# A change to a kernel

A Trainium2 kernel in raw Bass. Each change is traced through the code before it is run; then its result is given, and at the end why.

## The inputs

From the reference program:

~~~python
D_MODEL = 1024
BATCH = 1
SEQ = 256
DEPTH = 2
GRID_W = 64
CTX_LEN = 256
NORM_EPS = 1e-6
ROPE_BASE = 10000.0
DEEPNORM_ALPHA = (2.0 * DEPTH) ** 0.25
DEEPNORM_BETA = (8.0 * DEPTH) ** -0.25
MLA_HEADS = 8
MLA_Q_LORA = 256
MLA_KV_LORA = 128
MLA_NOPE = 64
MLA_ROPE = 32
MLA_V = 64
MLA_SCALE = (MLA_NOPE + MLA_ROPE) ** -0.5
DN_HEADS = 8
DN_HEAD_DIM = 64
DN_WIDTH = DN_HEADS * DN_HEAD_DIM
DN_CONV = 5
DN_CHUNK = 64
GQA_HEADS = 8
GQA_KV_HEADS = 2
GQA_GROUP = GQA_HEADS // GQA_KV_HEADS
GQA_HEAD_DIM = 64
GQA_SCALE = GQA_HEAD_DIM ** -0.5
WINDOW = 128
Q_BLOCK = 128
N_EXPERTS = 64
TOP_K = 8
N_GROUPS = 8
TOPK_GROUPS = 4
EXPERT_DIM = 256
SHARED_DIM = 256
ROUTED_SCALE = 2.5
EXPERT_BLOCK = 128
IN_SIZES = (MLA_Q_LORA, MLA_KV_LORA, MLA_ROPE,
            3 * DN_WIDTH, 2 * DN_HEADS, 2 * DN_HEADS, DN_WIDTH,
            GQA_HEADS * GQA_HEAD_DIM, GQA_KV_HEADS * GQA_HEAD_DIM, GQA_KV_HEADS * GQA_HEAD_DIM,
            3 * D_MODEL)
D_IN = sum(IN_SIZES)
~~~

The reference program's inputs, by name, type and shape:

~~~text
x: float32 [1, 256, 1024]
c: float32 [1, 1024]
ctx: float32 [1, 256, 1024]
c_ctx: float32 [1024]
w_ada: float32 [2, 1024, 6144]
b_ada: float32 [2, 6144]
w_in: float32 [2, 1024, 6336]
mla_q_norm: float32 [2, 256]
mla_kv_norm: float32 [2, 128]
w_uq: float32 [2, 256, 768]
w_ukv: float32 [2, 128, 1024]
dn_conv: float32 [2, 5, 1536]
dn_a_log: float32 [2, 2, 8]
dn_dt_bias: float32 [2, 2, 8]
dn_norm: float32 [2, 64]
gqa_sink: float32 [2, 8]
w_o_mla: float32 [2, 512, 1024]
w_o_dn: float32 [2, 512, 1024]
w_o_gqa: float32 [2, 512, 1024]
w_out: float32 [2, 1024, 1024]
ln1_g: float32 [2, 1024]
ln1_b: float32 [2, 1024]
w_router: float32 [2, 1024, 64]
router_bias: float32 [2, 64]
w_exp_gate: float32 [2, 64, 1024, 256]
w_exp_up: float32 [2, 64, 1024, 256]
w_exp_down: float32 [2, 64, 256, 1024]
w_sh_gate: float32 [2, 1024, 256]
w_sh_up: float32 [2, 1024, 256]
w_sh_down: float32 [2, 256, 1024]
ln2_g: float32 [2, 1024]
ln2_b: float32 [2, 1024]
~~~

## The kernel

This version passes the check below. Parts that the changes do not touch are left out, as marked.

~~~python
from contextlib import ExitStack
import numpy as np
import concourse.bass as bass
from concourse import mybir
F32 = mybir.dt.float32
I32 = mybir.dt.int32
ALU = mybir.AluOpType
ACT = mybir.ActivationFunctionType
AX = mybir.AxisListType
P = 128
D = 1024
KT = D // P
DEPTH = 2
SEG = 256
T = 2 * SEG
NT = T // P
# ... lines 17 to 30 left out
NE, TOPK, NG, TOPG = 64, 8, 8, 4
FE = 256
# ... lines 33 to 38 left out
FAR = 1 << 14
# ... lines 40 to 73 left out
        for f, nm in ((np.cos, "cos"), (np.sin, "sin")):
# ... lines 75 to 96 left out
        self.eng, self.sem, self.n = eng, sem, 0
    def add(self, ins):
        ins.then_inc(self.sem, 1)
        self.n += 1
    def sync(self):
        self.eng.wait_ge(self.sem, self.n)
    def run(self, ins):
        self.add(ins)
        self.sync()
def trunk(nc, a, out, depth=DEPTH):
    with ExitStack() as ctx:
# ... lines 108 to 111 left out
        def sem(name):
            if name not in taken:
                taken[name] = shared[len(taken)]
            return taken[name]
        def own_sem(name):
            return ctx.enter_context(nc.semaphore(name))
        X = sb("X", [P, NT, D])
        UT = sb("UT", [P, KT, T])
        CB = sb("CB", [P, NCONST])
        BIG = sb("BIG", [P, 27904 + 3 * 4096])
# ... lines 122 to 130 left out
        PS = ctx.enter_context(nc.psum_tensor("PS", [P, 8, 512], F32))
# ... lines 132 to 135 left out
        def cst(name):
            o, n = CAT[name]
            return CB[:, o:o + n]
        ident = cst("ident")
        def ar(off, *dims):
            n = int(np.prod(dims))
            v = AR[:, off:off + n]
            if len(dims) == 1:
                return v
            names = "abcde"[:len(dims)]
            return v.rearrange(f"p ({' '.join(names)}) -> p {' '.join(names)}", **{c: k for c, k in zip(names[1:], dims[1:])})
# ... lines 147 to 155 left out
        s_dve = own_sem("s_dve_chain")
# ... lines 157 to 227 left out
        def stage_mod():
            s_c, s_cs, s_ps, s_ev, s_st = (sem(f"s_mod_{x}") for x in ("c", "cs", "ps", "ev", "st"))
# ... lines 230 to 261 left out
        def stage_u(l, t0):
            nm = "s_u0_"
            s_m, s_u, s_tp, s_te, s_t1 = (sem(nm + x) for x in ("m", "u", "tp", "te", "t1"))
            mb, u, tmp = ar(B0 + 10240, 2, 2, D), ar(B0, 2, D), ar(B0 + 2048, 2, D)
            tiles = list(range(t0, NT))
# ... lines 267 to 338 left out
        O_MLA, O_GQA, _ = OT
# ... lines 340 to 344 left out
        def stage_mla(l, t0):
            s_g, s_ms, s_rt, s_cn, s_tp, s_te, s_pj, s_pe_, s_rq, s_kk, s_hp, s_he = (
# ... lines 347 to 491 left out
        def stage_attend(l, gqa, t0):
            nm = f"s_at{int(gqa)}_"
            s_sc, s_mx, s_ex, s_es, s_p, s_t, s_pt, s_pv, s_o = (sem(nm + x) for x in ("sc", "mx", "ex", "es", "p", "t", "pt", "pv", "o"))
# ... lines 495 to 513 left out
            def pe(e):
                def scores(s):
                    t, hp = steps[s]
# ... lines 517 to 544 left out
                def values(s):
                    t, hp = steps[s]
# ... lines 547 to 573 left out
            def act(e, ch):
                for s in range(n + late + 1):
# ... lines 576 to 596 left out
                    if p >= 0:
                        t, hp = steps[p]
                        e.wait_ge(s_pv, 2 * p + 2)
                        e.activation(dst[:, hp, t * P:(t + 1) * P], PS[:, 6, 0:P], ACT.Copy).then_inc(s_o, 1)
# ... lines 601 to 604 left out
            def sp_after(e):
                if l == 0 and gqa:
                    e.wait_ge(s_ae, len(ADA_LATER))
                    for part in parts:
                        ada_store(e, *part, s_ab)
                    e.wait_ge(s_ab, 96 * len(parts))
            def dve(e, ch):
                if gqa:
                    ch.run(e.tensor_scalar(nsink, sink, -1.0, None, ALU.mult))
                for s in range(n + 1):
                    if s < n:
                        t, hp = steps[s]
                        nk = keys(s)
                        for j in range(2):
                            i = 2 * s + j
                            e.wait_ge(s_sc, i + 1)
# ... lines 621 to 625 left out
                        if gqa:
                            ch.sync()
                            ch.run(e.tensor_tensor(pair(nmx, s), pair(nmx, s), nsink[:, 2 * hp:2 * hp + 2], ALU.min))
                            e.tensor_tensor(pair(ds, s), pair(nmx, s), sink[:, 2 * hp:2 * hp + 2], ALU.add).then_inc(s_mx, 1)
# ... lines 630 to 669 left out
        def stage_dn_prep(l, t0):
            nm = f"s_dp_"
            s_w, s_zp, s_xc, s_cv, s_sl, s_tp, s_te, s_cw, s_ab, s_sq, s_ss, s_rt, s_sc, s_nrm, s_nrp, s_qp, s_qe, s_g, s_gp, s_ga, s_gb, s_gz, s_rv, s_bg, s_dz, s_m, s_cd, s_df, s_e = (
                sem(nm + x) for x in ("w", "zp", "xc", "cv", "sl", "tp", "te", "cw", "ab", "sq", "ss", "rt", "sc", "nrm", "nrp", "qp", "qe", "g", "gp", "ga", "gb", "gz", "rv", "bg", "dz", "m", "cd", "df", "e"))
# ... lines 674 to 685 left out
            def act(e, ch):
# ... lines 687 to 699 left out
                def scalars():
                    e.wait_ge(s_gp, 1)
# ... lines 702 to 725 left out
                for m in range(12 + 2):
                    if m >= 2:
                        i = m - 2
                        e.wait_ge(s_tp, i + 1)
                        e.activation(DT[:, :, i * P:(i + 1) * P], PS[:, 2 + i % 2, :].rearrange("p (t c) -> p t c", t=NT), ACT.Copy).then_inc(s_te, 1)
# ... lines 731 to 744 left out
                    if m == 12:
                        for i in range(2 * NT):
# ... lines 747 to 749 left out
                            e.activation(dst[:, :, t * P:(t + 1) * P], PS[:, 4 + i % 2, :].rearrange("p (j q) -> p j q", j=4), ACT.Copy).then_inc(s_qe, 1)
                    if 1 <= m <= 12:
                        i = m - 1
                        e.wait_ge(s_cv, i + 1)
                        e.activation(YC[:, i % 2], YC[:, i % 2], ACT.Silu).then_inc(s_sl, 1)
                    if m < 12:
# ... lines 756 to 760 left out
                        e.activation(XC[:, m % 2, :, 2:2 + SEG], PS[:, m % 2, :].rearrange("p (s n) -> p s n", s=2), ACT.Copy).then_inc(s_xc, 1)
            def dve(e, ch):
# ... lines 763 to 792 left out
                def sums(t):
                    e.wait_ge(s_sq, t + 1)
                    e.tensor_reduce(ss[:, t, :], sq[:, t % 2, :].rearrange("p (h n) -> p h n", n=HD), AX.X, ALU.add).then_inc(s_ss, 1)
                def norms():
# ... lines 797 to 799 left out
                    e.sem_inc(s_sc, 1)
# ... lines 801 to 833 left out
            def pe(e):
# ... lines 835 to 840 left out
                def scalars():
# ... lines 842 to 848 left out
                    x.then_inc(s_gp, 1)
                def decays():
                    e.wait_ge(s_m, 1)
# ... lines 852 to 894 left out
            def pool(e, ch):
                e.wait_ge(s_zp, 4)
                e.wait_ge(s_g, 2)
                tri = cst("tri").rearrange("p (a b n) -> p a b n", a=1, b=1).broadcast_to([P, 2, 4, CH])
                for u in range(2):
                    m = e.tensor_tensor(DD[:, :, u], per_parity(g2[:, u, 0]), tri, ALU.mult)
                m.then_inc(s_m, 1)
                eye = cst("eye").rearrange("p (o a w) -> p o a w", o=1, w=2)
                ch.run(e.tensor_copy(odd(W0), eye[:, :, :, 1].broadcast_to([P, 2 * H, CH // 2])))
                e.wait_ge(s_bg, 1)
                for to, of in ((begs, beg), (egcs, egc)):
                    for d in range(2):
                        ch.run(e.tensor_copy(to[half(0), :, d], of[half(0), d]))
                        ch.run(e.tensor_copy(to[half(1), :, d], of[half(1), 1 - d]))
                e.wait_ge(s_dz, 1)
                for u in range(2):
                    e.wait_ge(s_e, u + 1)
                    ch.add(e.tensor_tensor(A0[:, :, u], DD[:, :, u], per_parity(beta[:, u, 0]), ALU.mult))
                ch.sync()
                first = cst("nlvl0").rearrange("p (o n) -> p o n", o=1).broadcast_to([P, 2 * H, CH // 2])
                e.tensor_tensor(even(W0), even(A0), first, ALU.mult)
                e.wait_ge(s_sc, 1)
                for t in range(2, NT):
                    qk = DT[:, t, 0:D].rearrange("p (h n) -> p h n", n=HD)
                    e.tensor_tensor(qk, qk, ss[:, t, :].rearrange("p (h o) -> p h o", o=1).broadcast_to([P, 16, HD]), ALU.mult).then_inc(s_nrp, 1)
# ... lines 920 to 924 left out
        def stage_dn_scan(l, t0):
            nm = f"s_ds_"
            (s_m, s_gc, s_df, s_e, s_fa, s_fm, s_dt, s_kk, s_kq, s_qk, s_a, s_n, s_n0, s_jm, s_vk, s_vb, s_kg, s_tk, s_tq,
             s_ws, s_t, s_wt, s_vn, s_kv, s_o1, s_o2, s_S, s_od, s_S2) = (sem(nm + x) for x in (
                 "m", "gc", "df", "e", "fa", "fm", "dt", "kk", "kq", "qk", "a", "n", "n0", "jm", "vk", "vb", "kg", "tk", "tq",
                 "ws", "t", "wt", "vn", "kv", "o1", "o2", "S", "od", "S2"))
            s_r, s_tr, s_tc, s_x, s_xm, s_y = ([sem(f"{nm}{x}{g}") for g in range(2)] for x in ("r", "tr", "tc", "x", "xm", "y"))
# ... lines 932 to 949 left out
            TT = spare(1024, 2, 2, 4, CH)
# ... lines 951 to 993 left out
            def pe(e):
                rev, blk = cst("rev"), cst("blk")
                quads = [(u, c, c if u == 0 else 1 - c) for u in range(2) for c in range(2)]
                def decays(s):
                    e.wait_ge(s_m, s + 1)
# ... lines 999 to 1043 left out
                def level_y(s, v, g):
                    e.wait_ge(s_xm[g], 5 * s + v)
                    e.wait_ge(s_tc[g], 5 * s + v)
                    W = W0 if v == 1 else TT
# ... lines 1048 to 1139 left out
            def act(e, ch):
# ... lines 1141 to 1157 left out
                def other_half(s, v):
                    for g in range(2):
# ... lines 1160 to 1165 left out
                        W = W0 if v == 1 else TT
# ... lines 1167 to 1169 left out
                def v_new(s, k):
                    e.wait_ge(s_wt, 2 * s + k + 1)
                    e.activation(VN, steps(0), ACT.Copy).then_inc(s_vn, 1)
                e.sem_inc(s_e, 2)
                turned_keys(0)
                for s in range(n):
# ... lines 1176 to 1187 left out
                    e.activation(VK.rearrange("p t h n -> p t (h n)"), PS[:, RT:RT + 2, :], ACT.Copy).then_inc(s_vk, 1)
# ... lines 1189 to 1197 left out
            def dve(e, ch):
# ... lines 1199 to 1202 left out
                def gram_tiles(s):
# ... lines 1204 to 1213 left out
                    e.tensor_tensor(w, w, over_heads(first(cst("eye"), 0).rearrange("p a b -> p (a b)"), 2 * H), ALU.add).then_inc(s_n0, 1)
# ... lines 1215 to 1220 left out
                def level_xm(s, v, g):
                    e.wait_ge(s_x[g], 5 * s + v)
                    e.tensor_tensor(flat(XM[:, g]), of_set(XY[g], 0), over_heads(cst(f"lvl{v}")), ALU.mult).then_inc(s_xm[g], 1)
# ... lines 1224 to 1299 left out
            def pool(e, ch):
                def decay_columns(s):
                    for u in range(2):
                        m = e.tensor_tensor(DD[:, :, u], per_parity(g2[:, u, s]), cst("tri").rearrange("p (a b n) -> p a b n", a=1, b=1).broadcast_to([P, 2, 4, CH]), ALU.mult)
                    m.then_inc(s_m, 1)
# ... lines 1305 to 1307 left out
                def first_factors(s):
# ... lines 1309 to 1312 left out
                    e.tensor_tensor(firsts(every(W0), 0), firsts(every(A[s % 2]), 0), over_heads(cst("nlvl0"), 2 * H), ALU.mult).then_inc(s_fm, 1)
                def query_factors(s):
                    if s in outs:
                        if s - 2 in outs:
                            e.wait_ge(s_o2, 4 * (s - 1 - outs[0]))
                        e.tensor_tensor(every(QKD[s % 2]), every(DD), over_heads(cst("tri"), 2 * H), ALU.mult).then_inc(s_dt, 1)
# ... lines 1319 to 1336 left out
                e.sem_inc(s_m, 1)
# ... lines 1338 to 1360 left out
        def stage_dn_out(l, t0):
            s_nw, s_sum, s_sq, s_ss, s_rt, s_z, s_o, s_tp, s_te = (sem(f"s_do_{x}") for x in ("nw", "sum", "sq", "ss", "rt", "z", "o", "tp", "te"))
# ... lines 1363 to 1367 left out
            tiles = range(t0, NT)
            nt = len(tiles)
            def act(e, ch):
                e.dma_start(nw, a["dn_norm"][l:l + 1, :].broadcast_to([P, HD])).then_inc(s_nw, 16)
                e.activation(zs[:, t0:NT], DZ[:, t0:NT], ACT.Silu).then_inc(s_z, 1)
# ... lines 1373 to 1378 left out
                for i, t in enumerate(tiles):
                    e.wait_ge(s_tp, i + 1)
                    e.activation(O_DN[:, :, t * P:(t + 1) * P], PS[:, 4 + i % 2, :].rearrange("p (j q) -> p j q", j=4), ACT.Copy).then_inc(s_te, 1)
# ... lines 1382 to 1430 left out
        def stage_merge(l, t0):
            nm = f"s_mg_"
            s_gp, s_sg, s_op, s_tm, s_mt, s_ld, s_yp, s_ye, s_var, s_std, s_nx, s_next, s_t1, s_u, s_tp, s_te = (
                sem(nm + x) for x in ("gp", "sg", "op", "tm", "mt", "ld", "yp", "ye", "var", "std", "nx", "next", "t1", "u", "tp", "te"))
            s_ud = [sem(f"{nm}ud{i}") for i in range(2)]
# ... lines 1436 to 1443 left out
            tiles = range(t0, NT)
            nt = len(tiles)
            src = (O_MLA, O_DN, O_GQA)
            def pe(e):
                for b in range(3):
                    for mt in range(KT):
# ... lines 1450 to 1453 left out
                        if i >= 2:
                            e.wait_ge(s_sg, i - 1)
                        for k in range(KT):
                            m = e.matmul(PS[:, i % 2, n0:T], w[:, k, (mt % 4) * P:(mt % 4 + 1) * P], UT[:, k, n0:T], start=k == 0, stop=k == KT - 1)
                        m.then_inc(s_gp, 1)
                        if mt % 4 == 3:
                            e.wait_ge(s_gp, i + 1)
# ... lines 1461 to 1476 left out
                for ti in range(nt + 1):
                    if ti < nt:
                        t = tiles[ti]
                        for c in range(2):
# ... lines 1481 to 1483 left out
                            if i >= 4:
                                e.wait_ge(s_ye, i - 3)
                            for k in range(KT):
                                m = e.matmul(PS[:, 4 + i % 4, :], MT[:, k, t * P:(t + 1) * P], w[c][:, k, :], start=k == 0, stop=k == KT - 1)
                            m.then_inc(s_yp, 1)
                    if ti == nt:
                        e.wait_ge(s_yp, 2 * nt)
# ... lines 1491 to 1502 left out
            def act(e, ch):
# ... lines 1504 to 1506 left out
                for i in range(3 * KT):
                    e.wait_ge(s_gp, i + 1)
                    if i >= KT:
                        e.wait_ge(s_tm, i - KT + 1)
                    e.activation(SGb[:, i % KT, n0:T], PS[:, i % 2, n0:T], ACT.Sigmoid).then_inc(s_sg, 1)
                e.wait_ge(s_op, 3 * KT)
                modulation(e, l, (3, 4), mb, s_next, range(t0 // 2, 2))
                for i, t in enumerate(tiles):
# ... lines 1515 to 1517 left out
                    for g in range(2):
                        e.wait_ge(s_tp, 2 * i + g + 1)
                        e.activation(UT[:, 4 * g:4 * g + 4, t * P:(t + 1) * P],
                                     PS[:, (2 * i + g) % 4, :].rearrange("p (k q) -> p k q", k=4), ACT.Copy).then_inc(s_te, 1)
                for q in range(2):
                    e.wait_ge(s_ud[q], 8 * nt)
            def dve(e, ch):
                for i in range(3 * KT):
                    mt = i % KT
                    e.wait_ge(s_op, i + 1)
                    e.wait_ge(s_sg, i + 1)
# ... lines 1529 to 1531 left out
                    e.tensor_tensor(o, SGb[:, mt, n0:T], PS[:, 2 + i % 2, n0:T], ALU.mult).then_inc(s_tm, 1)
                e.wait_ge(s_ld, 64 if t0 == 0 else 48)
                e.wait_ge(s_next, 64 if t0 == 0 else 32)
                for ti, t in enumerate(tiles):
                    for c in range(2):
                        i = 2 * ti + c
                        e.wait_ge(s_yp, i + 1)
                        o = slice(c * 512, (c + 1) * 512)
                        e.tensor_tensor(ty[:, i % 2, :], PS[:, 4 + i % 4, :], GM[:, t // 2, 0, o], ALU.mult).then_inc(s_ye, 1)
                        e.wait_ge(s_ye, i + 1)
# ... lines 1542 to 1546 left out
                    e.wait_ge(s_t1, ti + 1)
                    if ti >= 2:
                        e.wait_ge(s_tp, 2 * (ti - 1))
                        e.wait_ge(s_ud[ti % 2], 16 * (ti // 2))
                    e.tensor_tensor(u[:, ti % 2, :], tmp[:, ti % 2, :], mb[:, t // 2, 0, :], ALU.add).then_inc(s_u, 1)
            def pool(e, ch):
                for i in range(KT, 3 * KT):
                    e.wait_ge(s_tm, i + 1)
                    if i >= 2 * KT:
                        e.wait_ge(s_mt, i - 2 * KT + 1)
                    mt = i % KT
                    e.tensor_tensor(MT[:, mt, n0:T], MT[:, mt, n0:T], TM[:, i % 2, n0:T], ALU.add).then_inc(s_mt, 1)
            return dict(act=act, pe=pe, dve=dve, pool=pool)
        FS = ar(0, NT, D)
        R0 = 4096
        DEST = ar(R0, NT, NE)
        RV = ar(R0 + 256, NT, NE)
        WK = sm(1000, TOPK, NT)
        M0 = R0 + 512
        XG = ar(M0, 2, 512)
# ... lines 1567 to 1574 stand in the diff
            SC, SEL, MK, W, EQ, CUM, RM, TMP = (ar(Q0 + 256 * i, NT, NE) for i in range(8))
            PR = ar(Q0 + 2048, NT, NG, NG)
            PE_ = ar(Q0 + 2304, NT, NG, NG)
            M8 = ar(Q0 + 2560, NT, NG, 8)
            BIAS = ar(Q0 + 2816, NE)
            CNT, NBK, CB_, T64 = (ar(Q0 + 2880 + 64 * i, NE) for i in range(4))
# ... lines 1581 to 1586 stand in the diff
            be, over, v1, v2, CATOT = (sm(268 + i, 1) for i in range(5))
            NA, CA = (ar(Q0 + 4736 + 64 * i, NE) for i in range(2))
            PLA, PLB = (ar(Q0 + 4864 + 80 * i, NBASE) for i in range(2))
            def tb(v, n):
                return v.rearrange("p (o n) -> p o n", o=1).broadcast_to([P, nt, n])
            def act(e, ch):
                e.dma_start(BIAS, a["router_bias"][l:l + 1, :].broadcast_to([P, NE])).then_inc(s_b, 16)
                e.wait_ge(s_lg, 1)
# ... lines 1595 to 1613 stand in the diff
                    for k in range(KT):
                        m = e.matmul(PS[:, 0, t * NE:(t + 1) * NE], UT[:, k, t * P:(t + 1) * P], w[:, k, :], start=k == 0, stop=k == KT - 1)
                m.then_inc(s_lg, 1)
                e.wait_ge(s_lg, 1)
                e.sem_inc(s_wfree, 1)
                landed(e, ("shgu", l))
                landed(e, ("shd", l))
                wg, wu = slot(("shgu", l), 0, KT, FE), slot(("shgu", l), KT * FE, KT, FE)
                wd = slot(("shd", l), 0, 2, D)
                for i in range(nt + 1):
# ... lines 1624 to 1634 stand in the diff
                        if j >= 1:
                            e.wait_ge(s_he, j)
# ... lines 1637 to 1650 stand in the diff
                                e.wait_ge(s_ye, 2 * j + c - 1)
                            for k in range(2):
                                m = e.matmul(PS[:, 6 + c, :], HTs[:, j % 2, k, :], wd[:, k, c * 512:(c + 1) * 512], start=k == 0, stop=k == 1)
# ... lines 1654 to 1666 stand in the diff
                for t in tiles:
                    for g in range(NG):
# ... lines 1669 to 1676 stand in the diff
                ch.add(e.tensor_tensor(PR[:, R], gj, gi, ALU.is_gt))
                ch.run(e.tensor_tensor(PE_[:, R], gj, gi, ALU.is_equal))
                ch.run(e.tensor_tensor(PE_[:, R], PE_[:, R], low, ALU.mult))
                ch.run(e.tensor_tensor(PR[:, R], PR[:, R], PE_[:, R], ALU.add))
                ch.run(e.tensor_reduce(RK[:, R], PR[:, R], AX.X, ALU.add))
                ch.run(e.tensor_scalar(GMK[:, R], RK[:, R], float(TOPG), None, ALU.is_lt))
                ch.run(e.tensor_scalar(RK[:, R], GMK[:, R], 1.0, -MASKED, ALU.subtract, ALU.mult))
                def grp(v):
                    return v.rearrange("p t (g o) -> p t g o", o=1).broadcast_to([P, nt, NG, 8])
# ... lines 1686 to 1692 left out
                ch.add(e.tensor_tensor(MK[:, R], SEL[:, R], thr, ALU.is_gt))
                ch.run(e.tensor_tensor(EQ[:, R], SEL[:, R], thr, ALU.is_equal))
                ch.run(e.tensor_reduce(NGT[:, R], MK[:, R], AX.X, ALU.add))
                ch.run(e.tensor_scalar(NGT[:, R], NGT[:, R], -1.0, float(TOPK), ALU.mult, ALU.add))
                ones = cst("ones")[:, 0:NE]
                for t in tiles:
                    ch.add(e.tensor_tensor_scan(CUM[:, t, :], ones, EQ[:, t, :], 0.0, ALU.mult, ALU.add))
                ch.sync()
                ch.run(e.tensor_tensor(CUM[:, R], CUM[:, R], NGT[:, R].rearrange("p (t o) -> p t o", o=1).broadcast_to([P, nt, NE]), ALU.is_le))
# ... lines 1702 to 1727 stand in the diff
                for b in range(1, nt * P // CAP):
                    ch.run(e.scalar_tensor_tensor(out=NBK, in0=CNT, scalar=float(b * CAP), in1=NBK, op0=ALU.is_gt, op1=ALU.add))
                pos = PS[:, 1, t0 * NE:NT * NE].rearrange("p (t n) -> p t n", t=nt)
                if t0:
                    ch.run(e.tensor_tensor_scan(CB_, ones, NBK, 0.0, ALU.mult, ALU.add))
                    ch.run(e.tensor_tensor(T64, CB_, NBK, ALU.subtract))
                    ch.run(e.tensor_scalar(T64, T64, float(CAP), 1.0, ALU.mult, ALU.add))
                    ch.run(e.tensor_tensor(DEST[:, R], pos, tb(T64, NE), ALU.add))
# ... lines 1736 to 1741 stand in the diff
                else:
                    ch.run(e.tensor_scalar(NA, CNT, float(CAP), None, ALU.is_gt))
                    for m in range(2, T // (2 * CAP) + 1):
                        ch.run(e.scalar_tensor_tensor(out=NA, in0=CNT, scalar=float((2 * m - 1) * CAP), in1=NA, op0=ALU.is_gt, op1=ALU.add))
                    ch.run(e.scalar_tensor_tensor(out=NBK, in0=NA, scalar=-2.0, in1=NBK, op0=ALU.mult, op1=ALU.add))
                    ch.add(e.tensor_tensor_scan(CA, ones, NA, 0.0, ALU.mult, ALU.add))
                    ch.run(e.tensor_tensor_scan(CB_, ones, NBK, 0.0, ALU.mult, ALU.add))
                    ch.run(e.tensor_copy(CATOT, CA[:, NE - 1:NE]))
                    ch.run(e.tensor_tensor(be, CA[:, NE - 1:NE], CB_[:, NE - 1:NE], ALU.add))
# ... lines 1751 to 1755 left out
                    ch.run(e.tensor_scalar(T64, CB_, cst("rowid"), None, ALU.is_le))
                    ch.run(e.tensor_reduce(be, T64, AX.X, ALU.add))
                    ch.add(e.tensor_scalar(BEI[:, 1:2], be, float(NE - 1), None, ALU.min))
                    ch.run(e.tensor_tensor(v1, cst("rowid"), over, ALU.add))
                    ch.run(e.tensor_scalar(T64, CB_, v1, None, ALU.is_le))
                    ch.run(e.tensor_reduce(v2, T64, AX.X, ALU.add))
                    ch.run(e.tensor_scalar(T64, CA, cst("rowid"), None, ALU.is_le))
                    ch.run(e.tensor_reduce(v1, T64, AX.X, ALU.add))
                    ch.run(e.tensor_tensor(v2, v2, v1, ALU.subtract))
# ... lines 1765 to 1770 stand in the diff
                    ch.add(e.tensor_tensor(CA, CA, NA, ALU.subtract))
                    ch.run(e.tensor_scalar(NA, NA, 2.0 * CAP, None, ALU.mult))
                    ch.run(e.tensor_scalar(CA, CA, 2.0 * CAP, 1.0, ALU.mult, ALU.add))
                    ch.add(e.tensor_tensor(DEST[:, R], pos, tb(CA, NE), ALU.add))
                    ch.run(e.tensor_tensor(TMP[:, R], pos, tb(NA, NE), ALU.is_ge))
                    ch.run(e.tensor_tensor(TMP[:, R], TMP[:, R], tb(T64, NE), ALU.mult))
                    ch.run(e.tensor_tensor(DEST[:, R], DEST[:, R], TMP[:, R], ALU.add))
                    places = BASE.rearrange("p (n b) -> p n b", b=3)
                    tb_ = cst("iota")[:, 0:NBASE]
                    ch.run(e.tensor_scalar(be, over, float(CAP), float(AFTER_A), ALU.mult, ALU.add))
                    ch.add(e.tensor_scalar(places[:, :, 2], tb_, float(CAP), float(AFTER_A), ALU.mult, ALU.add))
                    ch.add(e.tensor_scalar(places[:, :, 0], tb_, 2.0 * CAP, None, ALU.mult))
                    ch.add(e.tensor_scalar(places[:, :, 1], tb_, 2.0 * CAP, float(CAP), ALU.mult, ALU.add))
                    ch.add(e.tensor_scalar(PLB, tb_, -float(CAP), be, ALU.mult, ALU.add))
                    ch.run(e.tensor_scalar(PLA, tb_, CATOT, None, ALU.is_ge))
                    ch.run(e.tensor_tensor(PLB, PLB, PLA, ALU.mult))
                    ch.run(e.tensor_tensor(places[:, :, 0], places[:, :, 0], PLB, ALU.add))
                    ch.run(e.scalar_tensor_tensor(out=places[:, :, 1], in0=PLA, scalar=-float(8 * AFTER_A), in1=places[:, :, 1], op0=ALU.mult, op1=ALU.add))
# ... lines 1789 to 1797 stand in the diff
            return (2, 1, 2, 1) if t0 == 0 else (1, 1, 1, 1)
        def stage_experts(l, t0):
            m_ = moe[l] = {k: [sem(f"s_moe_{k}{q}") for q in range(2)] for k in MOE} | moe_dma[l]
            s_own = sem("s_moe_own")
            s_tick = sem("s_moe_tick")
            m_["wl"] = [sem(f"s_moe_wl{i}") for i in range(SLOTS)]
            tiles = range(t0, NT)
            XT = ar(M0 + 1024, 2, 4, P)
            HB = ar(M0 + 2048, 2, FE)[half(1)]
            SGL = ar(M0 + 2560, 2, FE)[half(1)]
# ... lines 1808 to 1814 left out
            W = expert_slots()
# ... lines 1816 to 1825 left out
            def gather(e, b):
                q, col = b % 2, b % nb
                e.indirect_dma_start(out=XG[:, q, :], out_offset=None, in_=u_d.rearrange("t (h n) -> (t h) n", h=2),
                                     in_offset=bass.IndirectOffsetOnAxis(ap=IXG[:, col:col + 1], axis=0),
                                     bounds_check=2 * T - 1, oob_is_err=False).then_inc(s("xg", q), 16)
            def scatter(e, q):
                e.indirect_dma_start(out=y_d.rearrange("t (h n) -> (t h) n", h=2), out_offset=bass.IndirectOffsetOnAxis(ap=IXS[:, q:q + 1], axis=0),
                                     in_=YB[:, q, :], in_offset=None,
                                     bounds_check=2 * TOPK * T - 1, oob_is_err=False).then_inc(s("sc", q), 16)
            def pool(e, ch):
                e.wait_ge(s_own, 4)
                for q in range(2):
                    scatter(e, q)
                for b in range(3):
                    e.wait_ge(s("ixd", b % 2), upto(0, b))
                    if b == 2:
                        e.wait_ge(s("tr", 0), 1)
                    gather(e, b)
                with e.Fori(0, pairs(e)) as i:
                    for b in range(nb + 1):
                        if b < nb:
                            e.wait_ge(s("ixd", 1 - b % 2), upto(i, b + 3))
                            e.sem_inc(s_tick, 1)
                            gather(e, b + 3)
                        if b:
                            e.wait_ge(s("ye", 1 - b % 2), upto(i, b - 1, 2))
                            e.sem_inc(s_tick, 1)
                            scatter(e, 1 - b % 2)
# ... lines 1854 to 1862 left out
            def rows_of_slots(e, q):
                e.matmul(PS[:, 7, CAP:CAP + 1], ROWS[used, q], cst("first32")[used], start=True, stop=True).then_inc(s("ixp", q), 1)
            def down(e, i, b):
                q, sl = b % 2, slot_of[b]
                e.wait_ge(s("hte", q), upto(i, b))
                e.wait_ge(s("ye", q), upto(i, b))
# ... lines 1869 to 1917 left out
            def act(e, ch):
                def turned_rows(q):
                    e.activation(XT[:, q], PS[:, q, :].rearrange("p (k n) -> p k n", k=4), ACT.Copy).then_inc(s("xt", q), 1)
                def both_halves(q):
                    e.activation(ROWS[used, q], PS[used, 7, 0:CAP].rearrange("p (o n) -> p o n", o=1).broadcast_to([32 * len(tiles), 2, CAP]), ACT.Copy).then_inc(s("re", q), 1)
# ... lines 1923 to 1929 left out
                with e.Fori(0, pairs(e)) as i:
                    for b in range(nb):
# ... lines 1932 to 1934 left out
                        e.activation(SGL[:, q, :], PS[half(0), 2 + q, 0:FE], ACT.Silu).then_inc(s("sg", q), 1)
# ... lines 1936 to 1943 left out
                        e.activation(HT[:, q], PS[:, 4, 0:P].rearrange("p (k n) -> p k n", k=2), ACT.Copy).then_inc(s("hte", q), 1)
                n = pairs(e)
                for q in range(2):
                    e.wait_ge(s("xg", q), upto(n, 2 - q) * 16)
                    ch.run(e.activation(LAST, ident[:, 0:1], ACT.Copy))
                    e.wait_ge(s("sc", q), upto(n, 0) * 16)
                    ch.run(e.activation(LAST, ident[:, 0:1], ACT.Copy))
            def dve(e, ch):
                def one_hot(q, blk, sl, turn, own, used=None):
# ... lines 1953 to 1955 left out
                    e.tensor_tensor(DC[:, t0:NT].rearrange("p (t o) -> p t o", o=1), DEST[:, t0:NT, bass.ds(x, 1)],
                                    base[:, bass.ds(blk, 1)].rearrange("p (t o) -> p t o", o=1).broadcast_to([P, len(tiles), 1]), ALU.subtract).then_inc(s_own, 1)
                    e.tensor_copy(RC[:, t0:NT].rearrange("p (t o) -> p t o", o=1), RV[:, t0:NT, bass.ds(x, 1)]).then_inc(s_own, 1)
# ... lines 1959 to 1962 left out
                def indices(b, own):
                    q, col = b % 2, b % nb
                    e.tensor_scalar(IXV[:, col:col + 1], PS[:, 7, CAP:CAP + 1], cst("halfid"), None, ALU.add).then_inc(s_own, 1)
                    e.wait_ge(s_own, own + 1)
                    e.tensor_scalar(IXG[:, col:col + 1], IXV[:, col:col + 1], 2 * FAR | (2 * T - 1), None, ALU.bitwise_and).then_inc(s("ixd", q), 1)
                def results(i, b, own):
                    q = b % 2
                    e.wait_ge(s("y", q), upto(i, b, nb // 2 + 1))
                    e.wait_ge(s("sc", q), upto(i, b) * 16)
                    e.tensor_copy(IXS[:, q:q + 1], IXV[:, b:b + 1]).then_inc(s_own, 1)
                    e.wait_ge(s_own, own + 1)
                    e.tensor_copy(YB[:, q, :], PS[:, 5 + q, :]).then_inc(s("ye", q), 1)
                for q in range(2):
                    for x in ("h", "ye"):
                        e.sem_inc(s(x, q), 1)
                    e.memset(IXS[:, q:q + 1], 2 * FAR).then_inc(s_own, 1)
# ... lines 1979 to 1983 left out
                with e.Fori(0, pairs(e)) as i:
                    for b in range(nb):
# ... lines 1986 to 1988 left out
                        e.wait_ge(s("sg", q), upto(i, b))
                        e.wait_ge(s("ht", q), upto(i, b))
                        e.tensor_tensor(HB[:, q, :], SGL[:, q, :], PS[half(1), 2 + q, 0:FE], ALU.mult).then_inc(s("h", q), 1)
# ... lines 1992 to 1999 left out
        def load_experts(sp, l, done):
            m_ = moe[l]
            W = expert_slots()
# ... lines 2003 to 2006 left out
            with sp.Fori(0, n) as i:
                for sl in range(SLOTS):
# ... lines 2009 to 2014 left out
                    sp.dma_start(W[:, sl, 4096:6144], a["w_exp_down"][l, bass.ds(x, 1)].rearrange("o (p k) n -> p (o k n)", k=2)).then_inc(m_["wl"][sl], 16)
        def stage_combine(l, t0):
            more = l < depth - 1
            nm = f"s_cb_"
            s_ld, s_dg, s_sm, s_dn, s_ad, s_var, s_std, s_x, s_t1, s_u, s_tp, s_te, s_out = (
                sem(nm + x) for x in ("ld", "dg", "sm", "dn", "ad", "var", "std", "x", "t1", "u", "tp", "te", "out"))
            NB, KB = 4, 2
            s_yr = [sem(f"{nm}yr{i}") for i in range(NB)]
# ... lines 2023 to 2029 left out
            tiles = range(t0, NT)
            nt = len(tiles)
# ... lines 2032 to 2035 left out
            def act(e, ch):
                def load(i):
# ... lines 2038 to 2042 left out
                    e.dma_start(YR[:, i % NB], y_d.rearrange("(k t) d -> t k d", k=TOPK)[t * P:(t + 1) * P, k:k + KB, :]).then_inc(s_yr[i % NB], 16)
# ... lines 2044 to 2057 left out
                for i, t in enumerate(tiles):
# ... lines 2059 to 2063 left out
                    if more:
                        for g in range(2):
                            e.wait_ge(s_tp, 2 * i + g + 1)
                            e.activation(UT[:, 4 * g:4 * g + 4, t * P:(t + 1) * P],
                                         PS[:, (2 * i + g) % 4, :].rearrange("p (k q) -> p k q", k=4), ACT.Copy).then_inc(s_te, 1)
                    else:
                        e.wait_ge(s_x, i + 1)
                        e.dma_start(out[0, (t - 2) * P:(t - 1) * P, :], X[:, t, :]).then_inc(s_out, 16)
                if not more:
                    e.wait_ge(s_out, 16 * nt)
# ... lines 2074 to 2099 left out
            def dve(e, ch):
                def first(i):
                    t = tiles[i]
                    loaded(e, i * per)
                    e.scalar_tensor_tensor(out=FS[:, t, :], in0=YR[:, i * per % NB, 0, :], scalar=WK[:, 0, t:t + 1], in1=FS[:, t, :], op0=ALU.mult, op1=ALU.add).then_inc(s_dn, 1)
# ... lines 2105 to 2174 left out
        def run_sync(sp, n):
            nonlocal ended
            if n == 0:
                send(sp, 3)
                for i in range(4):
                    sp.dma_start(X[:, i, :], (a["ctx"][0], a["x"][0])[i // 2][(i % 2) * P:(i % 2 + 1) * P, :]).then_inc(s_const, 16)
# ... lines 2181 to 2237 left out
~~~

## The check

Each version is built for the chip and then run in the instruction-level simulator with its race detector on. The run must end, and the outputs must be finite and agree with the reference within bounds. A version can fail by a data race, a semaphore race, a deadlock, NaN or inf, wrong values, a read of memory that it has not written, or a refusal by the build. The simulator fills memory that was never written with NaN and refuses most reads of bytes that still belong to an earlier tile. The race detector takes semaphore waits and drains, with what follows from them, as order. Queue order serves between TensorE's matmuls and transposes, except in the row-tile case below; on another engine it does not order a compute instruction's write after an earlier compute instruction's read, whatever the distance. It also counts as data races, when nothing orders them, two engines on one PSUM bank and 32-partition quadrant, reads included; two matmuls from different row tiles of one tiling mode into one bank and quadrant; and two Pool instructions in which different Q7 cores both read or both write the same 16 partitions, the cores being counted from each operand's start partition. A wait on an engine's compute instruction covers its earlier compute instructions. Most reads of SBUF or PSUM bytes last written under another tensor's name are refused, padding included.

## Change 1, to the kernel above

~~~diff
--- before.py
+++ after.py
@@ -1567,8 +1567,8 @@
         BASE = ar(M0 + 7300, NBASE * 3)
         def stage_route(l, t0):
             nm = f"s_ro_"
-            s_b, s_lg, s_sc, s_m, s_ct, s_ti, s_be, s_gp, s_sg, s_h, s_hp, s_he, s_yp, s_ye, s_cs = (
-                sem(nm + x) for x in ("b", "lg", "sc", "m", "ct", "ti", "be", "gp", "sg", "h", "hp", "he", "yp", "ye", "cs"))
+            s_b, s_lg, s_sc, s_m, s_ct, s_bi, s_be, s_gp, s_sg, s_h, s_hp, s_he, s_yp, s_ye = (
+                sem(nm + x) for x in ("b", "lg", "sc", "m", "ct", "bi", "be", "gp", "sg", "h", "hp", "he", "yp", "ye"))
             tiles = range(t0, NT)
             nt = len(tiles)
             Q0 = M0 + 2048
@@ -1581,6 +1581,7 @@
             HS = ar(Q0 + 3200, 2, FE)
             SGs = ar(Q0 + 3712, 2, FE)
             HTs = ar(Q0 + 4224, 2, 2, P)
+            UPs = ar(14848, 2, FE)
             GS, RK, GMK = (sm(128 + 32 * i, NT, NG) for i in range(3))
             V8, NGT, SUM = sm(224, NT, 8), sm(256, NT), sm(260, NT)
             n64 = sm(264, 1)
@@ -1595,19 +1596,37 @@
                 e.activation(SC[:, t0:NT], PS[:, 0, t0 * NE:NT * NE].rearrange("p (t n) -> p t n", t=nt), ACT.Sigmoid).then_inc(s_sc, 1)
                 for i in range(nt):
                     e.wait_ge(s_gp, i + 1)
-                    e.activation(SGs[:, i % 2], PS[:, 2 + i % 2, 0:FE], ACT.Silu).then_inc(s_sg, 1)
+                    if i >= 2:
+                        e.wait_ge(s_h, i - 1)
+                    e.activation(SGs[:, i % 2], PS[:, 2 + i % 2, 0:FE], ACT.Silu)
+                    e.activation(UPs[:, i % 2], PS[:, 2 + i % 2, FE:2 * FE], ACT.Copy).then_inc(s_sg, 1)
                     e.wait_ge(s_hp, i + 1)
                     e.activation(HTs[:, i % 2], PS[:, 4, 0:256].rearrange("p (k q) -> p k q", k=2), ACT.Copy).then_inc(s_he, 1)
                     for c in range(2):
                         e.wait_ge(s_yp, 2 * i + c + 1)
                         e.activation(FS[:, t0 + i, c * 512:(c + 1) * 512], PS[:, 6 + c, :], ACT.Copy).then_inc(s_ye, 1)
-                e.wait_ge(s_ti, 1)
+            def sp_after(e):
+                e.wait_ge(s_bi, 1)
                 nl = 2 if t0 == 0 else 1
                 e.dma_start(blk_d[0:nl * P].rearrange("(p c) o -> p (c o)", c=nl), BEI[:, 0:nl]).then_inc(s_be, 16)
                 e.wait_ge(s_be, 16)
                 e.dma_start(EXPERT[:, 0:nl * P], blk_d[0:nl * P].rearrange("p o -> o p")).then_inc(s_be, 16)
                 e.wait_ge(s_be, 32)
+            def pool(e, ch):
+                for i in range(nt):
+                    e.wait_ge(s_sg, i + 1)
+                    if i >= 2:
+                        e.wait_ge(s_hp, i - 1)
+                    e.tensor_tensor(HS[:, i % 2], SGs[:, i % 2], UPs[:, i % 2], ALU.mult).then_inc(s_h, 1)
             def pe(e):
+                def counts():
+                    e.wait_ge(s_m, 1)
+                    for t in tiles:
+                        for t2 in range(t0, t + 1):
+                            m = e.matmul(PS[:, 1, t * NE:(t + 1) * NE], cst("ones" if t2 < t else "before"), MK[:, t2, :], start=t2 == t0, stop=t2 == t)
+                    for t in tiles:
+                        m = e.matmul(PS[:, 1, 256:256 + NE], cst("ones"), MK[:, t, :], start=t == t0, stop=t == NT - 1)
+                    m.then_inc(s_ct, 1)
                 landed(e, ("router", l))
                 w = slot(("router", l), 0, KT, NE)
                 for t in tiles:
@@ -1624,11 +1643,13 @@
                     if i < nt:
                         t = t0 + i
                         if i >= 2:
-                            e.wait_ge(s_h, i - 1)
+                            e.wait_ge(s_sg, i - 1)
                         for half, ww in ((0, wg), (1, wu)):
                             for k in range(KT):
                                 m = e.matmul(PS[:, 2 + i % 2, half * FE:(half + 1) * FE], UT[:, k, t * P:(t + 1) * P], ww[:, k, :], start=k == 0, stop=k == KT - 1)
                         m.then_inc(s_gp, 1)
+                    if i == 1:
+                        counts()
                     if i >= 1:
                         j = i - 1
                         e.wait_ge(s_h, j + 1)
@@ -1637,14 +1658,6 @@
                         for k in range(2):
                             m = e.transpose(PS[:, 4, k * P:(k + 1) * P], HS[:, j % 2, k * P:(k + 1) * P], ident)
                         m.then_inc(s_hp, 1)
-                        if j == nt - 1:
-                            e.wait_ge(s_m, 1)
-                            for t in tiles:
-                                for t2 in range(t0, t + 1):
-                                    m = e.matmul(PS[:, 1, t * NE:(t + 1) * NE], cst("ones" if t2 < t else "before"), MK[:, t2, :], start=t2 == t0, stop=t2 == t)
-                            for t in tiles:
-                                m = e.matmul(PS[:, 1, 256:256 + NE], cst("ones"), MK[:, t, :], start=t == t0, stop=t == NT - 1)
-                            m.then_inc(s_ct, 1)
                         e.wait_ge(s_he, j + 1)
                         for c in range(2):
                             if j >= 1:
@@ -1654,13 +1667,9 @@
                             m.then_inc(s_yp, 1)
                 e.wait_ge(s_yp, 2 * nt)
                 e.sem_inc(s_wfree, 2)
-            def shared_hidden(e, i):
-                e.wait_ge(s_sg, i + 1)
-                if i >= 2:
-                    e.wait_ge(s_hp, i - 1)
-                e.tensor_tensor(HS[:, i % 2], SGs[:, i % 2], PS[:, 2 + i % 2, FE:2 * FE], ALU.mult).then_inc(s_h, 1)
             def dve(e, ch):
                 R = slice(t0, NT)
+                ch.run(e.memset(XG, 0.0))
                 e.wait_ge(s_b, 16)
                 e.wait_ge(s_sc, 1)
                 ch.run(e.tensor_tensor(SEL[:, R], SC[:, R], tb(BIAS, NE), ALU.add))
@@ -1669,8 +1678,6 @@
                         ch.add(e.max(M8[:, t, g, :], SEL[:, t, g * 8:(g + 1) * 8]))
                 ch.sync()
                 ch.run(e.tensor_tensor(GS[:, R], M8[:, R, :, 0], M8[:, R, :, 1], ALU.add))
-                if 0 < nt:
-                    shared_hidden(e, 0)
                 gj = GS[:, R].rearrange("p t (o j) -> p t o j", o=1).broadcast_to([P, nt, NG, NG])
                 gi = GS[:, R].rearrange("p t (i o) -> p t i o", o=1).broadcast_to([P, nt, NG, NG])
                 low = cst("glow").rearrange("p (o i j) -> p o i j", o=1, i=NG).broadcast_to([P, nt, NG, NG])
@@ -1702,26 +1709,11 @@
                 ch.run(e.tensor_tensor(EQ[:, R], EQ[:, R], CUM[:, R], ALU.mult))
                 ch.run(e.tensor_tensor(MK[:, R], MK[:, R], EQ[:, R], ALU.add))
                 e.sem_inc(s_m, 1)
-                if 1 < nt:
-                    shared_hidden(e, 1)
                 ch.run(e.tensor_tensor(W[:, R], SC[:, R], MK[:, R], ALU.mult))
                 ch.run(e.tensor_reduce(SUM[:, R], W[:, R], AX.X, ALU.add))
                 ch.run(e.reciprocal(NGT[:, R], SUM[:, R]))
                 ch.run(e.tensor_tensor(W[:, R], W[:, R], NGT[:, R].rearrange("p (t o) -> p t o", o=1).broadcast_to([P, nt, NE]), ALU.mult))
                 ch.run(e.tensor_scalar(W[:, R], W[:, R], ROUTED_SCALE, None, ALU.mult))
-                for t in tiles:
-                    ch.add(e.tensor_tensor_scan(RM[:, t, :], ones, MK[:, t, :], 0.0, ALU.mult, ALU.add))
-                ch.sync()
-                ch.run(e.tensor_tensor(RM[:, R], RM[:, R], MK[:, R], ALU.mult))
-                if 2 < nt:
-                    shared_hidden(e, 2)
-                for k in range(TOPK):
-                    ch.run(e.scalar_tensor_tensor(out=TMP[:, R], in0=RM[:, R], scalar=float(k + 1), in1=W[:, R], op0=ALU.is_equal, op1=ALU.mult))
-                    ch.run(e.tensor_reduce(WK[:, k, R], TMP[:, R], AX.X, ALU.add))
-                if 3 < nt:
-                    shared_hidden(e, 3)
-                ch.run(e.tensor_scalar(RV[:, R], RM[:, R], 2.0 * T, -2.0 * (T + FAR), ALU.mult, ALU.add))
-                ch.run(e.tensor_tensor(RV[:, R], RV[:, R], cst("tokid")[:, R].rearrange("p (t o) -> p t o", o=1).broadcast_to([P, nt, NE]), ALU.add))
                 e.wait_ge(s_ct, 1)
                 ch.run(e.tensor_copy(CNT, PS[:, 1, 256:256 + NE]))
                 ch.run(e.tensor_scalar(NBK, CNT, 0.0, None, ALU.is_gt))
@@ -1736,6 +1728,7 @@
                     ch.run(e.tensor_scalar(T64, CB_, cst("rowid"), None, ALU.is_le))
                     ch.run(e.tensor_reduce(be, T64, AX.X, ALU.add))
                     ch.run(e.tensor_scalar(BEI[:, 0:1], be, float(NE - 1), None, ALU.min))
+                    e.sem_inc(s_bi, 1)
                     ch.run(e.tensor_scalar(be, CB_[:, NE - 1:NE], 1.0 / SLOTS, None, ALU.mult))
                     ch.run(e.tensor_scalar(CNT[:, 0:TURNS[t0 > 0]], cst("iota")[:, 0:TURNS[t0 > 0]], be, None, ALU.is_lt))
                     ch.run(e.tensor_reduce(n64, CNT[:, 0:TURNS[t0 > 0]], AX.X, ALU.add))
@@ -1765,6 +1758,7 @@
                     ch.run(e.tensor_scalar(be, CA[:, NE - 1:NE], cst("rowid"), None, ALU.is_le))
                     ch.run(e.scalar_tensor_tensor(out=v1, in0=v2, scalar=be, in1=v1, op0=ALU.mult, op1=ALU.add))
                     ch.run(e.tensor_scalar(BEI[:, 0:1], v1, float(NE - 1), None, ALU.min))
+                    e.sem_inc(s_bi, 1)
                     ch.run(e.tensor_tensor(T64, CB_, NBK, ALU.subtract))
                     ch.run(e.tensor_scalar(T64, T64, float(CAP), float(AFTER_A), ALU.mult, ALU.add))
                     ch.run(e.scalar_tensor_tensor(out=T64, in0=CA, scalar=-2.0 * CAP, in1=T64, op0=ALU.mult, op1=ALU.add))
@@ -1789,9 +1783,16 @@
                 ch.run(e.tensor_tensor(DEST[:, R], DEST[:, R], MK[:, R], ALU.mult))
                 ch.run(e.tensor_scalar(DEST[:, R], DEST[:, R], 1.0, None, ALU.subtract))
                 ch.run(e.tensor_copy(NPAIR[:, :], n64[0:1]))
-                ch.run(e.memset(XG, 0.0))
-                e.sem_inc(s_ti, 1)
-            return dict(act=act, pe=pe, dve=dve)
+                for t in tiles:
+                    ch.add(e.tensor_tensor_scan(RM[:, t, :], ones, MK[:, t, :], 0.0, ALU.mult, ALU.add))
+                ch.sync()
+                ch.run(e.tensor_tensor(RM[:, R], RM[:, R], MK[:, R], ALU.mult))
+                for k in range(TOPK):
+                    ch.run(e.scalar_tensor_tensor(out=TMP[:, R], in0=RM[:, R], scalar=float(k + 1), in1=W[:, R], op0=ALU.is_equal, op1=ALU.mult))
+                    ch.run(e.tensor_reduce(WK[:, k, R], TMP[:, R], AX.X, ALU.add))
+                ch.run(e.tensor_scalar(RV[:, R], RM[:, R], 2.0 * T, -2.0 * (T + FAR), ALU.mult, ALU.add))
+                ch.run(e.tensor_tensor(RV[:, R], RV[:, R], cst("tokid")[:, R].rearrange("p (t o) -> p t o", o=1).broadcast_to([P, nt, NE]), ALU.add))
+            return dict(act=act, pe=pe, dve=dve, pool=pool, sp_after=sp_after)
         def expert_slots():
             return BIG[:, 27904 - 2 * 6144:27904 + 2 * 6144].rearrange("p (s n) -> p s n", s=SLOTS)
         def blocks_of_slots(t0):
~~~

### Trace

1. The diff, hunk by hunk.
 - Semaphores: `s_ti` and `s_cs` go, `s_bi` comes (15 names to 14).
 - `UPs = ar(14848, 2, FE)`: 512 new floats of the arena.
 - ACT: waits on `s_h` from trip 2, a second activation from bank 2+i%2 into `UPs`; the two expert-table DMAs leave ACT.
 - New `sp_after` holds those DMAs behind `s_bi`; new `pool` forms HS.
 - PE: `counts()` moves from the last trip to `i == 1`; the bank 2/3 gate becomes `s_sg`.
 - DVE: `shared_hidden` goes; the XG memset moves first; RM, WK and RV move to the end; `s_bi` rises after each BEI column 0 write.
 - The return dict gains `pool` and `sp_after`.

2. Does `UPs` overlap anything live? M0 = 4096+512 = 4608 and Q0 = 6656. XG is 4608..5632. The route scratch ends with PLB, at most Q0+4864+160 = 11680. BASE starts at 11908; PLA and PLB are spaced 80 apart for NBASE, so BASE should end by 12148. UPs is 14848..15360. `expert_slots` begins at BIG 27904-12288 = 15616, above it if the arena starts at BIG 0, a line left out. FS is 0..4096. The printed ranges are disjoint; the left-out definitions near XG are not guessed at.

3. The ACT to Pool to PE ring, nt = 4.
 - Trip 0: ACT waits `s_gp`>=1, reads bank 2 columns 0..255 into SGs[0], then 256..511 into UPs[0], and the second raises `s_sg` to 1. The first activation carries no increment. Pool's `s_sg`>=1 covers it, since a wait on an engine's compute instruction covers its earlier compute instructions.
 - Pool writes HS[0] from SGs[0] and UPs[0], raising `s_h` to 1. All operands are SBUF, so the Trainium skill's rule in the GPSIMD page that this engine has no PSUM access is respected; that is why the up half is copied first.
 - PE waits `s_h`>=1, transposes into bank 4, `s_hp` = 1.
 - Trip 2: ACT waits `s_h`>=1, so Pool has finished with SGs[0] and UPs[0] before both are rewritten. Pool waits `s_sg`>=3 and `s_hp`>=1, so the transposes of HS[0] are done.
 - Trip 3: `s_h`>=2, `s_hp`>=2, slot 1, same reasoning.
 Reuse of all three buffers closes with those two `i - 1` waits.

4. Banks 2 and 3. At i = 2, PE waits `s_sg`>=1: both ACT reads of bank 2 from trip 0 are complete. At i = 3, `s_sg`>=2. The old gate needed DVE's `s_h` because DVE read the bank; nobody but ACT reads it now, and ACT's later read carries the increment. While ACT reads bank 2, PE writes bank 3. The up matmul's `start` clears the bank's written bits after the gate group has ended, so no partial sum is lost.

5. Can `counts()` at i == 1 deadlock? PE there waits `s_m`>=1. DVE reaches `e.sem_inc(s_m, 1)` after `s_b`>=16 and `s_sc`>=1 only, now that the `shared_hidden` calls with their `s_sg` and `s_hp` waits are gone. `s_sc` comes from ACT before its loop, after `s_lg`, which PE has raised already. ACT then sits in trip 0 on `s_hp`>=1, which follows counts. Chain: PE router, ACT sigmoid, DVE mask, PE counts, PE transposes, ACT. No cycle. With nt = 2 the loop runs i = 0, 1, 2 and counts runs once.

6. Bank 1. PE writes positions and totals, `s_ct` rises on the last matmul, DVE reads `PS[:, 1, ...]` only after `s_ct`>=1. PE's later writes go to banks 2, 3, 4, 6, 7. The column groups run one after another within PE. MK is read by PE and DVE at once after `s_m`, and no printed line writes MK afterwards.

7. Trip order in PE. At i = 1, j = 0: `s_h`>=1; then `s_he`>=1, `s_yp`. At i = 4 only j = 3 remains: `s_h`>=4, `s_he`>=3 before bank 4 is rewritten, `s_he`>=4 before the output matmuls. Pool's fourth product needs `s_sg`>=4, which ACT raises after `s_gp`>=4 and `s_h`>=2. Everything drains.

8. Moved DVE block. Do RM, WK and RV still get the right sources? RM scans MK; `ones` is defined earlier. W (Q0+768..1024) is scaled before `s_ct`, and no printed branch line writes W. TMP is rewritten only after `ch.run` finished its use in DEST. RV reads RM after a synced multiply. Each `ch.run` waits on the whole chain count, so same-engine read-after-write, which the Trainium skill's Vector page says DRAIN does not protect, is covered. The final `ch.run` leaves everything landed.

9. XG memset at the start. Is XG touched in between? The printed route buffers start at Q0 = 6656, beyond XG's 5632, so the zeros survive until the gathers. Earlier readers of those bytes belong to the merge stage; the stage boundary is left out, but ACT's unguarded DMA into BIAS at the stage's head relies on the same boundary.

10. `s_bi` and the table. For t0 = 0, BEI column 1 is a `ch.add` followed by several `ch.run`s, then column 0 by `ch.run`, then `sem_inc(s_bi, 1)`: both columns are in place when SP reads `BEI[:, 0:2]`. For t0 = 2 one column, `nl` = 1. No printed line rewrites BEI afterwards. SP waits `s_be`>=16 between the DRAM write and read of `blk_d`, then 32, so one DMA is in flight per count. HWDGE from SP is legal.

11. Who reads EXPERT, and is SP's place right? `load_experts` runs on SP itself, so its reads follow `s_be`>=32 in that engine's stream. `sp_after` is also defined in `stage_attend`, where it waits on another engine, so the hook is an existing one. Could SP hold back weights that PE needs before `s_bi`? `run_sync`'s body and the order of the sends are left out; the name and its attend use point to after the sends. No cycle is visible. How stage-end semaphore recycling treats SP is likewise unseen.

12. Weighing: no printed access is unordered and no wait lacks its increment. The riskiest new access is ACT's rewrite of SGs and UPs while Pool reads them, closed by `e.wait_ge(s_h, i - 1)`. The remaining doubt is SP's schedule and the arena around 14848. The forecast is that it passes.

Verdict before the run: it passes the check (chance of passing: 79 in 100).

### Result

The version passed the check. It also gave the right result on a Trainium2 chip.

## Why change 1 passed

A near version failed with a data race:

~~~text
RaceCondition: Single-core race (core 0)
WRITE(BIG) without proper synchronization with prior op READ(BIG) which is Pool instruction #89, but this WRITE is only synchronized with Pool instructions through #88.
Prior Instruction I-7427 :  PL TensorTensor wait:S[s_stage26]>=1 out=[dt.float32@BIG_set+9856:[[40192, 128], [1, 256]]] in=[dt.float32@BIG_set+10368:[[40192, 128], [1, 256]], dt.float32@BIG_set+11712:[[40192, 128], [1, 256]]] op=AluOpType.mult  update:S[s_stage27]++1
[cut]
~~~

From that version to this one:

~~~diff
--- before.py
+++ after.py
@@ -1582,5 +1582,5 @@
             SGs = ar(Q0 + 3712, 2, FE)
             HTs = ar(Q0 + 4224, 2, 2, P)
-            UPs = ar(Q0 + 5056, 2, FE)
+            UPs = ar(14848, 2, FE)
             GS, RK, GMK = (sm(128 + 32 * i, NT, NG) for i in range(3))
             V8, NGT, SUM = sm(224, NT, 8), sm(256, NT), sm(260, NT)
~~~

The easiest break was the address of `UPs`. Pool reads it while DVE is in a part of the stage that never waits for Pool: `counts()` runs at `i == 1`, before PE's `e.wait_ge(s_h, j + 1)`, so DVE passes `e.wait_ge(s_ct, 1)` without any product being finished. A DVE write into `UPs` would be unordered.

`UPs = ar(14848, 2, FE)` covers 14848 to 15360. `BASE` starts at M0 + 7300 = 11908 and `expert_slots` at 15616, so the printed ranges are disjoint.

In the near version Q0 + 5056 = 11712, so `UPs` covered 11712 to 12224 and slot 0 11712 to 11968. `BASE` at 11908 shares the last 60 floats of slot 0. The message's Pool multiply has `HS` at 9856, `SGs` at 10368 and `UPs` at 11712. Its wait of 1, on the semaphore just before the one it raises, makes it trip 0 (`s_sg`, then `s_h`). The writing instruction is cut; likely it is a DVE write through `places`, the view of `BASE`, in the `t0 == 0` branch.

The rule is the check's, seen in the message: a write must be ordered after another engine's earlier read of the same bytes. Here no such shared bytes remain in the printed ranges.

The trace in hindsight. The forecast was right. Step 2 decided it: it put `UPs` at 14848 to 15360 against `BASE` at 11908, the collision the near version had.

Step 9 is false where it says "The printed route buffers start at Q0 = 6656". `DEST` is at 4096 to 4352 and `RV` at 4352 to 4608; both end before `XG` at 4608, so the zeros still survive.

Step 2's open point, the arena starting at BIG 0, is settled by the message: `HS` at Q0 + 3200 = 9856 appears as offset 9856. Step 9's merge-stage readers and stage boundary, and step 11's place of `sp_after` in `run_sync`, rested on left-out lines; the run raised no fault there.

To carry over. When work moves to another engine with a new scratch buffer in a shared arena, compare the buffer's full range with every buffer that any engine writes while it is read, including ones defined outside the stage such as `BASE`. Where they overlap, look for a wait that covers the reader.
